# A change to a kernel

A Trainium2 kernel in raw Bass. Each change is traced through the code before it is run; then its result is given, and at the end why.

## The inputs

From the reference program:

~~~python
D_MODEL = 1024
BATCH = 1
SEQ = 256
DEPTH = 2
NORM_EPS = 1e-6
GLA_HEADS = 4
GLA_DV = D_MODEL // 8
GLA_DK = GLA_DV // 2
GLA_LOWRANK = 16
GLA_TAU = 16.0
GLA_CHUNK = 64
NSA_HEADS = 8
NSA_KV_GROUPS = 2
NSA_HEAD_DIM = D_MODEL // 16
CMP_BLOCK = 32
CMP_STRIDE = 16
CMP_HIDDEN = 4 * NSA_HEAD_DIM
SEL_BLOCK = 64
N_SELECT = 8
WINDOW = 512
Q_BLOCK = 128
D_INNER = 2 * D_MODEL
SSM_HEAD_DIM = 64
SSM_HEADS = D_INNER // SSM_HEAD_DIM
SSM_GROUPS = 4
SSM_STATE = 128
CONV_K = 4
SSM_CHUNK = 64
CONV_CH = D_INNER + 2 * SSM_GROUPS * SSM_STATE
FFN_DENSE = ((8 * D_MODEL // 3 + 127) // 128) * 128
N_EXPERTS = 8
TOP_K = 2
FFN_EXPERT = 7 * D_MODEL // 2
N_EVEN = (DEPTH + 1) // 2
N_ODD = DEPTH // 2
HYB_SPLITS = (GLA_HEADS * GLA_DK, GLA_HEADS * GLA_DK, GLA_HEADS * GLA_DV, GLA_LOWRANK, GLA_HEADS * GLA_DV,
              NSA_HEADS * NSA_HEAD_DIM, 6 * NSA_KV_GROUPS * NSA_HEAD_DIM, 3 * NSA_HEADS)
HYB_IN = sum(HYB_SPLITS)
SSM_SPLITS = (D_INNER, CONV_CH, SSM_HEADS)
def setup_inputs(seed=0):
    out = dict(first_inputs(seed))
    for name, value in second_inputs(seed + 1).items():
        if name != "x":
            out[name + "_2"] = value
    return out
def setup_inputs(seed=0):
    import zlib
    import numpy as np
    out = dict(_drawn_inputs(seed))
    spreads = {}
    factors = {'gla_gk_bias': 5.297,
     'nsa_cmp_pe': 4.675,
     'ssm_conv_b': 4.262,
     'ssm_d': 2.986,
     'pre_norm_gain_2': 2.835,
     'post_norm_gain_2': 3.711,
     'b_ada_2': 2.973}
    for name, (base, spread) in spreads.items():
        noise = np.random.default_rng([zlib.crc32(name.encode()), seed]).standard_normal(out[name].shape)
        drawn = base * np.exp(spread * noise) if base else spread * noise
        out[name] = __import__('jax').numpy.asarray(drawn.astype(out[name].dtype))
    for name, factor in factors.items():
        out[name] = (out[name] * factor).astype(out[name].dtype)
    return out
~~~

## The kernel

This version passes the check below. Parts that the changes do not touch are left out, as marked.

~~~python
import math
from collections import namedtuple
from contextlib import ExitStack, nullcontext
import numpy as np
import concourse.bass as bass
from concourse import mybir
F32 = mybir.dt.float32
F32R = mybir.dt.float32r
I32 = mybir.dt.int32
U32 = mybir.dt.uint32
ALU = mybir.AluOpType
ACT = mybir.ActivationFunctionType
# ... lines 13 to 24 left out
DENSE_TILES = 22
EXPERT_TILES = 28
N_EXP = 8
CAP = 128
NI = EXPERT_TILES // 2
# ... lines 30 to 33 left out
def const_layout():
    widths = [
        ("ident", 128), ("triu", 128), ("glam", 128), ("scanm", 256), ("dist", 512),
        ("cmpb", 240), ("cmpm", 240), ("dil", 512), ("caus", 512), ("iota", 8), ("freq", 8),
# ... lines 38 to 65 left out
    def when(self, name):
        return (None, 1) if self.known is None else self.known[name]
# ... lines 68 to 77 left out
class Banks:
    def __init__(self, k, turn=range(8), freed=None):
        self.k, self.turn, self.freed = k, list(turn), {} if freed is None else freed
    def only(self, *turn):
        return Banks(self.k, turn, self.freed)
# ... lines 83 to 87 left out
    def borrow(self, pe, name, *freed):
        self.hand(pe, self.turn[0], name, freed)
        return self.k.banks[self.turn[0]]
# ... lines 91 to 134 left out
class Kernel:
    def __init__(self, nc, ctx, d, out):
# ... lines 137 to 139 left out
        self.tick, self.when = self.ledger.tick, self.ledger.when
# ... lines 141 to 162 left out
        self.banks = [ctx.enter_context(nc.psum_tensor(f"ps{i}", [128, 512], F32)) for i in range(8)]
# ... lines 164 to 166 left out
        self.C = {n: self.cst[:, a:a + w] for n, (a, w) in CL.items()}
        self.V = {n: self.par[:, a:a + w] for n, (a, w) in PL.items()}
# ... lines 169 to 187 left out
    def start_over(self):
        self.banks_turn = Banks(self)
        self.back_banks = self.banks_turn
# ... lines 191 to 194 left out
class NormSpace:
    def __init__(self, arena):
        A = Space(arena)
        self.xn = A.get(NT, D)
        self.fulls = [A.get(4, 128) for _ in range(4)]
        self.end = A.at
class AttendSpace:
    def __init__(self, A, branches, n):
        self.p = [A.get(2, 256) for _ in range(n)]
        self.pT = [A.get(512) for _ in range(3)]
        self.mx = [A.get(2) for _ in range(4)]
        self.sums = [A.get(8) for _ in range(2 * branches)]
class HybridSpace:
    def __init__(self, k):
# ... lines 209 to 225 left out
        self.Sc = [A.get(2, 128) for _ in range(3)]
# ... lines 227 to 242 left out
class DenseSpace:
    def __init__(self, arena):
# ... lines 245 to 247 left out
        self.s = [A.get(2, T) for _ in range(2)]
class MambaSpace:
    def __init__(self, k):
        A, B = Space(k.arena), Space(k.macc)
        self.z = [A.get(NT, 512) for _ in range(2)]
        self.x = [A.get(NT, 512) for _ in range(3)]
# ... lines 254 to 259 left out
        self.raw = [A.get(T + 3) for _ in range(6)]
        self.cv = [A.get(T) for _ in range(6)]
        self.xd = [A.get(8, 64) for _ in range(2)]
        self.xe = A.get(8, 64)
        self.cbm = [A.get(128) for _ in range(2)]
        self.ys = [A.get(8, 64) for _ in range(2)]
# ... lines 266 to 269 left out
        self.Mt = [B.get(8, 128) for _ in range(2)]
        self.Sg = [B.get(512) for _ in range(2)]
        self.tmp = k.arena[:, HALF:2 * HALF].rearrange("p (a n) -> p a n", a=4)
        self.y = [[v[:, 4 * i:4 * i + 4, :] for v in pair] for pair in (k.rT, (k.hH, k.hL)) for i in range(2)]
class MoeSpace:
    def __init__(self, k):
# ... lines 276 to 280 left out
        self.lg, self.gt, self.sel, self.posm, self.over, self.m8 = (A.get(NT, 8) for _ in range(6))
        self.i8 = A.get(NT, 8).bitcast(U32)
        self.f8, self.wk, self.oh = (A.get(NT, 8) for _ in range(3))
        self.gate = A.get(D)
        after = A.at
        self.disp = [A.get(NT, CAP) for _ in range(2)]
        self.comb = [A.get(NT, CAP) for _ in range(2)]
        self.combT = [A.get(NT, 128) for _ in range(2)]
        self.hg = [[v[:, :, 128 * i:128 * i + 128] for v in (k.hH, k.hL)] for i in range(2)]
        self.act = [[v[:, i * 512:(i + 1) * 512].rearrange("p (k n) -> p k n", k=4) for v in (k.rH, k.rL)] for i in range(2)]
        self.s = [A.get(2, 256) for _ in range(3)]
        self.fulls = [A.get(4, 128) for _ in range(2)]
        self.y = [A.get(D) for _ in range(2)]
        A.at = after
        self.own = [A.get(HALF) for _ in range(2)]
        self.over_act = [A.get(4, T) for _ in range(2)]
        self.over_s = [A.get(2, T) for _ in range(2)]
class SecondSpace:
    def __init__(self, k):
        A = Space(k.arena)
        self.attend = AttendSpace(A, 1, 4)
        self.rt = [A.get(8, 8) for _ in range(4)]
# ... lines 303 to 313 left out
class Stream:
    def __init__(self, k):
# ... lines 316 to 329 left out
        us = units(DENSE_TILES)
        for u in range(-1, len(us)):
            if u + 1 < len(us):
                for j in range(us[u + 1][0] // 2, us[u + 1][0] // 2 + us[u + 1][1] // 2):
                    self.add_slots("dense_gu", d["dense_gu"], j, 1)
            if u >= 0:
                for q in range(us[u][1] // 2):
                    self.at["dense_down", us[u][0] // 2 + q] = len(self.halves)
# ... lines 338 to 396 left out
def split_vector(v, k, upto):
    while k.at_half["vector"] <= min(upto, len(k.stream.halves) - 1):
# ... lines 399 to 402 left out
        _, _, raw = landed(k, ("half", m))
# ... lines 404 to 413 left out
def mm(pe, out, a, b, start=True, stop=True):
    return pe.matmul(out, a, b, start=start, stop=stop, skip_group_check=True)
def turn(pe, k, out, in_, n=128):
    return pe.transpose(out, in_, k.C["ident"][0:n, 0:n])
# ... lines 418 to 429 left out
    S, tick, when = k.S, k.tick, k.when
# ... lines 431 to 434 left out
        n, part, before = (r // 2, r % 2, r - 2) if kind == "step" else (r - 2 * KD, 2, r - 1)
# ... lines 436 to 445 left out
        bank = k.banks[k.bank_of.get(f"mod{i}.sum", 0)]
# ... lines 447 to 452 left out
        bank = k.banks[k.bank_of.get(f"mod{i}.gates", 0)]
# ... lines 454 to 459 left out
def back_tensor(pe, k):
# ... lines 461 to 467 left out
    bank = k.back_banks.borrow(pe, f"mod{i}.{kind}" if kind == "sum" else f"mod{i}.gates", f"mod{i}.summed" if kind == "sum" else f"mod{i}.gated")
    pe.wait_ge(*k.when(steps))
    for j in range(lo, hi):
        last = mm(pe, bank[:, j:j + 1], k.macc[:, j * 128:(j + 1) * 128], k.C["ones"][:, 0:1])
    last.then_inc(*k.tick(k.S.mod_summed, f"mod{i}.sum" if kind == "sum" else f"mod{i}.gates"))
def back_steps(e, k, name, n, limit=None):
    step = back_tensor if name == "tensor" else back_vector
    for _ in range(n):
# ... lines 476 to 482 left out
    S, tick, when = k.S, k.tick, k.when
    v.wait_ge(*when(f"{name}.root"))
    v.reciprocal(y, t0).then_inc(*tick(S.vector_step, f"{name}.b"))
    v.wait_ge(*when(f"{name}.b"))
    v.tensor_tensor(t0, y, v2, ALU.mult).then_inc(*tick(S.vector_step, f"{name}.c"))
    v.wait_ge(*when(f"{name}.c"))
    v.tensor_tensor(t0, t0, y, ALU.mult).then_inc(*tick(S.vector_step, f"{name}.d"))
    v.wait_ge(*when(f"{name}.d"))
    v.tensor_scalar(t0, t0, -0.5, 1.5, ALU.mult, ALU.add).then_inc(*tick(S.vector_step, f"{name}.e"))
    v.wait_ge(*when(f"{name}.e"))
    v.tensor_tensor(y, y, t0, ALU.mult).then_inc(*tick(S.vector_step, f"{name}.y"))
    v.wait_ge(*when(f"{name}.y"))
# ... lines 495 to 502 stand in the diff
            bank = banks.take(pe, f"n{i}.{t}.{h}", f"n{i}.full{t}.{h}")
            for j in range(4):
                c = 4 * h + j
                last = turn(pe, k, bank[:, j * 128:(j + 1) * 128], k.norm_space.xn[:, t, c * 128:(c + 1) * 128])
            last.then_inc(*k.tick(k.S.norm_turned, f"n{i}.turn{t}.{h}"))
def norm_scalar(a, k, i):
    S, tick, when = k.S, k.tick, k.when
    fulls = k.norm_space.fulls
    for t in range(NT):
# ... lines 512 to 515 left out
        bank = k.banks[k.bank_of.get(f"n{i}.{t}.0", 0)]
# ... lines 517 to 525 left out
    S, tick, when = k.S, k.tick, k.when
# ... lines 527 to 538 left out
        bank = k.banks[k.bank_of.get(f"n{i}.{t}.1", 0)]
# ... lines 540 to 551 left out
def row_tensor(pe, k, name, cols, n, waits):
    for event in waits:
        pe.wait_ge(*k.when(event))
    for c in range(0, n, 4):
        bank = k.banks_turn.take(pe, f"{name}.{c}", f"{name}.copied{c}")
        for j in range(min(4, n - c)):
            last = mm(pe, bank[:, j * 128:(j + 1) * 128], cols[:, c + j:c + j + 1].broadcast_to([128, 128]), k.C["ident"])
# ... lines 559 to 562 left out
        bank = k.banks[k.bank_of.get(f"{name}.{c}", 0)]
        a.wait_ge(*k.when(f"{name}.row{c}"))
        a.activation(dst[:, c * 128:(c + m) * 128], bank[:, 0:m * 128], ACT.Copy).then_inc(*k.tick(k.S.row_copied, f"{name}.copied{c}"))
def gate_tensor(pe, k, name, i, banks):
    cols = k.mods[:, i, 16:24]
    pe.wait_ge(*k.when(f"mod{i}.gated"))
    for c in (0, 4):
        bank = banks.take(pe, f"{name}.gate.{c}", f"{name}.gate.copied{c}")
        for j in range(4):
            last = mm(pe, bank[:, j * 128:(j + 1) * 128], cols[:, c + j:c + j + 1].broadcast_to([128, 128]), k.C["ident"])
# ... lines 573 to 579 left out
def out_banks(pe, k, name, freed="squared"):
    for n in range(4):
        k.banks_turn.hand(pe, n, f"{name}.out{n}", (f"{name}.{freed}{n}",))
# ... lines 583 to 625 left out
            square(a, k, name, t, c, k.banks[k.bank_of.get(f"{name}.out{n}", 0)][:, :])
        if t == 0 and done:
            split_scalar(a, k, done - 1 - 2 + SPLITS)
def advance(live):
    live[:] = [track for track in live if next(track, track) is not track]
FEATURES = ("kv", "qb", "qk")
HYB_BACK = {"kv": 1, "qb": 1, "rest": 1, "qk": 1, "va": 1, "ra": 1}
def hybrid_tensor(pe, k):
    S, when = k.S, k.when
# ... lines 635 to 640 stand in the diff
    for name, width in HYB_ITEMS:
        m = k.stream.at["hyb", name]
        outs = [items.take(pe, f"{name}.{n}", *item_freed(name, n)) for n in range(2)]
        for q in range(4):
            w = [x.rearrange("p (k n) -> p k n", k=2) for x in half(pe, k, m + q)]
            for n in range(4 if name in FEATURES else 2):
                for kk in range(2):
                    c = 2 * q + kk
                    if name in FEATURES:
# ... lines 650 to 679 left out
def hybrid_scalar(a, k):
    S, tick, when, Y = k.S, k.tick, k.when, k.Y
# ... lines 682 to 684 left out
    for name, _ in HYB_ITEMS:
# ... lines 686 to 690 left out
        banks = [k.banks[k.bank_of.get(f"{name}.{n}", 0)] for n in range(2)]
# ... lines 692 to 716 left out
def hybrid_vector(v, k):
    S, tick, when, Y = k.S, k.tick, k.when, k.Y
# ... lines 719 to 721 left out
    for name, _ in HYB_ITEMS:
# ... lines 723 to 728 left out
        banks = [k.banks[k.bank_of.get(f"{name}.{n}", 0)] for n in range(2)]
# ... lines 730 to 757 left out
        bank = banks.take(pe, f"{name}.mix{c}", f"{name}.low{c}")
# ... lines 759 to 767 left out
        bank = k.banks[k.bank_of.get(f"{name}.mix{c}", 0)]
# ... lines 769 to 773 left out
        bank = k.banks[k.bank_of.get(f"{name}.mix{c}", 0)]
# ... lines 775 to 778 left out
def idle(n):
    for _ in range(n):
        yield
def gla_tensor(pe, k, banks, after):
    S, tick, when, Y = k.S, k.tick, k.when, k.Y
    bank = banks.take(pe, "gla.lr", "gla.lrT")
# ... lines 785 to 789 left out
    bank = banks.take(pe, "gla.z", "gla.z")
    pe.wait_ge(*when("gla.lrT"))
    for j in range(2):
        last = mm(pe, bank[:, j * 256:(j + 1) * 256], k.gkup[:, j * 128:(j + 1) * 128], Y.lrT[0:16, :])
    last.then_inc(*tick(S.gla_tensor, "gla.gates"))
    yield
    yield from idle(4)
    bank = banks.take(pe, "gla.ke", "gla.kem")
# ... lines 798 to 804 left out
    for t in range(NT):
        bank = banks.take(pe, f"gla.att{t}", f"gla.bounded{t}")
        for odd in range(2):
# ... lines 808 to 810 left out
            for q in range(2):
                last = mm(pe, bank[:, odd * 256 + q * 128:odd * 256 + (q + 1) * 128], Y.ka[hp, q, t * 128:(t + 1) * 128],
# ... lines 813 to 818 left out
    for t in range(NT):
        bank = banks.take(pe, f"gla.state{t}", f"gla.kept{t + 1}")
        for n in (2 * t, 2 * t + 1)[0:2 - t]:
# ... lines 822 to 824 left out
            for h in range(4):
                c = 256 * (n % 2) + (h // 2) * 128
                last = mm(pe, bank[64 * (h % 2):64 * (h % 2) + 64, c:c + 128], Y.kem[r, t, h * 64:(h + 1) * 64], Y.va[r, t, h * 128:(h + 1) * 128])
            last.then_inc(*tick(S.gla_tensor, "gla.first" if n == 0 else f"gla.stated{t}"))
        yield
    for t in range(NT):
        bank = banks.take(pe, f"gla.out{t}", f"gla.squared{4 * t + 3}")
        pe.wait_ge(*when(f"gla.masked{t}"))
        pe.wait_ge(*when("gla.kept0" if t == 0 else "gla.kept2"))
        for h in (0, 2, 1, 3):
# ... lines 835 to 838 left out
            last = mm(pe, bank[:, h * 128:(h + 1) * 128], Y.att[:, 2 * t + odd, q * 128:(q + 1) * 128], Y.va[:, t, h * 128:(h + 1) * 128], True, False)
            for s in range(2):
                n = 2 * t + s
                if n > 0:
                    last = mm(pe, bank[64 * s:64 * s + 64, h * 128:(h + 1) * 128], Y.qa[hp, q, n * 64:n * 64 + 64],
# ... lines 844 to 847 left out
    yield from idle(2)
    yield from mix_tensor(pe, k, "hyb", Y.mix, (0, 2), after, ("gla.done0", "gla.done1"))
def gla_scalar(a, k):
    S, tick, when, Y = k.S, k.tick, k.when, k.Y
    zf, lf = (x.rearrange("p j n -> p (j n)") for x in (Y.z, Y.la))
    yield from idle(2)
# ... lines 854 to 872 left out
    yield from idle(4)
    v8, t8 = k.st[:, 32:40], k.st[:, 48:56]
    for t in range(NT):
        bank = k.banks[k.bank_of.get(f"gla.out{t}", 0)]
# ... lines 877 to 887 left out
    yield from mix_scalar(a, k, "hyb", (0, 2))
def gla_vector(v, k):
    S, tick, when, Y = k.S, k.tick, k.when, k.Y
# ... lines 891 to 895 left out
    bank = k.banks[k.bank_of.get("gla.z", 0)]
# ... lines 897 to 909 left out
    for j in range(2):
        v.tensor_tensor_scan(Y.z[:, j, :], k.C["scanm"], Y.la[:, j, :], 0.0, ALU.mult, ALU.add).then_inc(*tick(S.gla_vector, "gla.scan"))
# ... lines 912 to 922 left out
    for t in range(NT):
        bank = k.banks[k.bank_of.get(f"gla.att{t}", 0)]
# ... lines 925 to 931 left out
        v.tensor_tensor(ab, ab, k.C["glam"].unsqueeze(1).broadcast_to([128, 4, 128]), ALU.mult).then_inc(*tick(S.gla_vector, f"gla.masked{t}"))
        yield
    for t in range(NT):
        bank = k.banks[k.bank_of.get(f"gla.state{t}", 0)]
# ... lines 936 to 947 left out
    yield from idle(2)
# ... lines 949 to 964 left out
    yield from mix_vector(v, k, "hyb", (0, 2))
# ... lines 966 to 968 left out
def compressed_tensor(pe, k, banks):
    S, tick, when, Y = k.S, k.tick, k.when, k.Y
    yield
    flat = banks.take(pe, "cmp.flat", "cmp.flat")
    for j in range(2):
        pe.wait_ge(*when(f"cmp.win{j}"))
        for q in range(4):
# ... lines 976 to 978 left out
            for m in range(4):
                last = mm(pe, flat[0:30, j * 256:(j + 1) * 256], Y.win[:, 4 * q + m, :], wv[:, m, :], q == 0 and m == 0, q == 3 and m == 3)
            last.then_inc(*tick(S.cmp_tensor, f"cmp.used{j}.{q}"))
            yield
    bank = banks.take(pe, "cmp.hid", "cmp.hid")
# ... lines 984 to 987 left out
    yield from idle(2)
    bank = banks.take(pe, "cmp.kv", "cmp.kcT", "cmp.vcm")
    pe.wait_ge(*when("cmp.gelu"))
    for g in range(2):
        for h in range(2):
            last = mm(pe, bank[64 * g:64 * g + 64, 0:15], k.cmp2[:, 0, h, :], Y.hid[:, h, 15 * g:15 * g + 15], h == 0, h == 1)
    for h in range(2):
        last = mm(pe, bank[0:120, 64:128], Y.four[:, h, :], k.cmp2[:, 1, h, :], h == 0, h == 1)
    last.then_inc(*tick(S.cmp_tensor, "cmp.valued"))
    yield
    bank = banks.take(pe, "cmp.s", "cmp.biased")
    pe.wait_ge(*when("cmp.kcT"))
    for g in range(2):
# ... lines 1001 to 1003 left out
        for t in range(NT):
            for h in range(4):
                c = 120 * t + 15 * (4 * g + h)
                last = mm(pe, bank[:, c:c + 15], Y.qb[hp, h, t * 128:(t + 1) * 128], Y.kcT[hp, :])
        last.then_inc(*tick(S.cmp_tensor, f"cmp.scored{g}"))
    yield
    yield from idle(2)
    bank = banks.take(pe, "cmp.p", "cmp.moved")
# ... lines 1012 to 1017 left out
    for t in range(NT):
        bank = banks.take(pe, f"cmp.o{t}", f"cmp.done{t}")
        pe.wait_ge(*when("cmp.moved"))
        mm(pe, bank[:, :], Y.pcT[0:120, t, :], Y.vcm[0:120, :, :].rearrange("p h n -> p (h n)")).then_inc(*tick(S.cmp_tensor, f"cmp.summed{t}"))
# ... lines 1022 to 1024 left out
    yield from gate_tensor(pe, k, "hyb", 0, banks)
def compressed_scalar(a, k):
    S, tick, when, Y = k.S, k.tick, k.when, k.Y
    yield from idle(8)
# ... lines 1029 to 1035 left out
    yield from idle(3)
# ... lines 1037 to 1044 left out
    yield from idle(3)
    yield from gate_scalar(a, k, "hyb", Y.gate)
def compressed_vector(v, k):
    S, tick, when, Y = k.S, k.tick, k.when, k.Y
# ... lines 1049 to 1065 left out
    bank = k.banks[k.bank_of.get("cmp.hid", 0)]
# ... lines 1067 to 1087 left out
    bank = k.banks[k.bank_of.get("cmp.kv", 0)]
    v.wait_ge(*when("cmp.valued"))
    v.tensor_copy(Y.kcT, bank[:, 0:15]).then_inc(*tick(S.cmp_vector, "cmp.kcT"))
    v.tensor_tensor(Y.vcm[0:120, :, :], bank[0:120, 64:128].unsqueeze(1).broadcast_to([120, 8, 64]),
                    k.C["heads"][0:120, :].unsqueeze(2).broadcast_to([120, 8, 64]), ALU.mult).then_inc(*tick(S.cmp_vector, "cmp.vcm"))
# ... lines 1093 to 1097 left out
    v.tensor_tensor(pf, k.banks[k.bank_of.get("cmp.s", 0)][:, 0:240], k.C["cmpb"], ALU.add).then_inc(*tick(S.cmp_vector, "cmp.biased"))
# ... lines 1099 to 1105 left out
    v.tensor_tensor(pf, pf, k.C["cmpm"], ALU.mult).then_inc(*tick(S.cmp_vector, "cmp.kept"))
# ... lines 1107 to 1131 left out
def attend_tensor(pe, k, name, A, branches, pairs, qT, kT, val, banks, held):
    S, tick, when = k.S, k.tick, k.when
    work = attend_work(branches)
    for i in range(len(work) + 4):
        if i < len(work):
# ... lines 1137 to 1139 left out
            for j in range(2):
                h = pairs[g][j]
                last = mm(pe, bank[:, j * 256:j * 256 + nk], qT(h)[:, t * 128:(t + 1) * 128], kT(b, h)[:, 0:nk])
# ... lines 1143 to 1153 left out
        if 0 <= i - 4:
# ... lines 1155 to 1159 left out
            for j in range(2):
                for s in range(t + 1):
                    c, h = j * (t + 1) + s, pairs[g][j]
                    last = mm(pe, k.banks[held[t]][:, h * 64:(h + 1) * 64], A.pT[n % 3][:, c * 128:(c + 1) * 128], val(b, h, s), s == 0, s == t)
            last.then_inc(*tick(S.att_valued, f"{name}.valued{n}"))
        yield
def attend_scalar(a, k, name, A, branches, pairs, before=None):
    S, tick, when = k.S, k.tick, k.when
# ... lines 1168 to 1189 left out
def attend_vector(v, k, name, A, branches, pairs, table, slope, finish, before=None):
    S, tick, when = k.S, k.tick, k.when
# ... lines 1192 to 1223 left out
def hybrid_attend_tensor(pe, k, banks):
    Y, when = k.Y, k.when
# ... lines 1226 to 1235 left out
    yield from mix_tensor(pe, k, "hyb", Y.mix, (4, 6), banks, ("nsa.done1.0", "nsa.done1.1"))
def hybrid_attend_scalar(a, k):
    yield from attend_scalar(a, k, "nsa", k.Y.attend, 2, NSA_PAIRS)
    yield from mix_scalar(a, k, "hyb", (4, 6))
def hybrid_attend_vector(v, k):
    S, tick, when, Y = k.S, k.tick, k.when, k.Y
# ... lines 1242 to 1254 left out
    yield from attend_vector(v, k, "nsa", Y.attend, 2, NSA_PAIRS, k.C["dist"], lambda h: 2.0 ** (-(h + 1)), finish)
    yield from mix_vector(v, k, "hyb", (4, 6))
def dense_tensor(pe, k):
    S, tick, when = k.S, k.tick, k.when
    norm_tensor(pe, k, 1, k.banks_turn.only(4, 5, 6, 7))
    turns = k.back_banks = k.banks_turn.only(4, 5, 6, 7)
# ... lines 1261 to 1266 left out
    us, tail = units(DENSE_TILES), []
    for u in range(-1, len(us)):
        if u + 1 < len(us):
            for it in range(us[u + 1][1] // 2):
                j = us[u + 1][0] // 2 + it
                outs = [turns.take(pe, f"up{j}.{q}", f"up{j}.gated{q}") for q in range(2)]
                for part in range(4):
                    hi, lo = (x.rearrange("p (k n) -> p k n", k=2) for x in half(pe, k, k.stream.at["dense_gu", j] + part))
                    for q in range(2):
                        for r in range(2):
                            c = 256 * r + 128 * q
                            for kk in range(2):
                                n = 2 * part + kk
                                last = mm3(pe, outs[q][:, 256 * r:256 * r + 256], [x[:, kk, c:c + 128] for x in (hi, lo)],
                                           [x[:, n, :] for x in (k.hH, k.hL)], n == 0 and r == 0, n == 7)
                    last.then_inc(k.S.half_used, 1)
# ... lines 1283 to 1288 stand in the diff
                if f + kk >= DENSE_TILES - 4:
                    tail.append((m, acts[u % 2], kk))
                    continue
                w = half(pe, k, m)
                for t in range(NT):
                    last = out_product(pe, k, w, acts[u % 2], kk, t, f + kk == 0, False)
                last.then_inc(k.S.half_used, 1)
                if kk % 2 == 0:
                    back_steps(pe, k, "tensor", 1, BACK_PAUSE)
    out_tail(pe, k, "ffn", tail)
def up_scalar(a, k, j):
    S, tick, when = k.S, k.tick, k.when
# ... lines 1301 to 1303 left out
        bank = k.banks[k.bank_of.get(f"up{j}.{q}", 0)]
# ... lines 1305 to 1315 left out
    S, tick, when = k.S, k.tick, k.when
    for q in range(2):
        n = 2 * j + q
        bank = k.banks[k.bank_of.get(f"up{j}.{q}", 0)]
# ... lines 1320 to 1328 left out
def dense_scalar(a, k):
    norm_scalar(a, k, 1)
    row_scalar(a, k, "ffn.gate", k.F.gate, 8)
    us = units(DENSE_TILES)
    done = 0
    for u in range(-1, len(us)):
        if u + 1 < len(us):
            for it in range(us[u + 1][1] // 2):
                j = us[u + 1][0] // 2 + it
# ... lines 1338 to 1342 left out
        if u >= 0:
            f, nt = us[u]
# ... lines 1345 to 1352 left out
def dense_vector(v, k):
    norm_vector(v, k, 1, "hyb")
    back_until(v, k, "vector", 1, "gates")
    us = units(DENSE_TILES)
    done = 0
    for u in range(-1, len(us)):
        if u + 1 < len(us):
            for it in range(us[u + 1][1] // 2):
                j = us[u + 1][0] // 2 + it
# ... lines 1362 to 1367 left out
        if u >= 0:
            f, nt = us[u]
# ... lines 1370 to 1372 left out
                split_vector(v, k, k.stream.at["dense_down", f // 2 + kk // 2] + kk % 2 + SPLITS)
                if kk % 2 == 0:
                    back_steps(v, k, "vector", 1, BACK_PAUSE)
                if kk == 0 and done < DENSE_TILES // 2 and k.stream.at["dense_gu", done] < k.stream.at["dense_down", f // 2]:
                    up_vector(v, k, done)
                    done += 1
    add_vector(v, k, "ffn", k.stream.first["ssm"], k.F.gate, ("ffn.gate.copied4",), k.F.tmp)
def scan_starts(j, q):
    return j == 0 and q == 1
def mamba_tensor(pe, k):
# ... lines 1383 to 1388 stand in the diff
    back_until(pe, k, "tensor", 2, "gates")
    live = [time_tensor(pe, k, beside), gate_tensor(pe, k, "ssm", 2, beside)]
    advance(live)
    for j in SSM_ORDER:
        m = k.stream.at["ssm", j]
        outs = [halves.take(pe, f"ssm{j}.{n}", f"ssm{j}.moved{n}") for n in range(2)]
        for q in range(4):
            hi, lo = (x.rearrange("p (k n) -> p k n", k=2) for x in half(pe, k, m + q))
            for n in range(4 if j >= 4 else 2):
# ... lines 1398 to 1409 left out
            if scan_starts(j, q):
                live.append(scan_tensor(pe, k, beside))
        if j >= 4:
            live.append(conv_tensor(pe, k, j, beside))
# ... lines 1414 to 1430 left out
    S, tick, when, M = k.S, k.tick, k.when, k.M
# ... lines 1432 to 1455 left out
    S, tick, when, M = k.S, k.tick, k.when, k.M
# ... lines 1457 to 1481 left out
    add_vector(v, k, "ssm", m + 16, M.gate, ("ssm.gate.copied4",), M.tmp)
def time_tensor(pe, k, banks):
    S, tick, when, M = k.S, k.tick, k.when, k.M
    bank = banks.take(pe, "dt", "dt.in")
    pe.wait_ge(*when("dtw.low"))
    for t in range(NT):
        o = bank[:, 64 * t:64 * t + 64]
        for c in range(KD):
            mm(pe, o, k.hH[:, c, t * 128:(t + 1) * 128], k.dtw3[:, c, :], c == 0, False)
# ... lines 1491 to 1496 stand in the diff
        mm(pe, bank[:, t * 32:(t + 1) * 32], k.C["triu"], M.a[:, t, :])
    mm(pe, bank[:, 64:96], k.C["ones"], M.a[:, 0, :]).then_inc(*tick(S.dt_tensor, "dt.cum"))
    yield
    yield
def time_scalar(a, k):
    S, tick, when, M = k.S, k.tick, k.when, k.M
    a.wait_ge(*when("dt.abs"))
    a.activation(M.sp2, M.sp2, ACT.Exp, scale=-1.0).then_inc(*tick(S.dt_scalar, "dt.exp"))
# ... lines 1505 to 1512 stand in the diff
    yield
def time_vector(v, k):
    S, tick, when, M = k.S, k.tick, k.when, k.M
    bv = k.banks[k.bank_of.get("dt", 0)][:, 0:128].rearrange("p (t n) -> p t n", t=2)
    v.wait_ge(*when("dt.mm"))
    v.tensor_tensor(M.sp, bv[:, :, 0:32], k.rows32[:, 0, :].unsqueeze(1).broadcast_to([128, NT, 32]), ALU.add).then_inc(*tick(S.dt_vector, "dt.bias"))
    v.wait_ge(*when("dt.bias"))
    v.tensor_tensor(M.sp, M.sp, bv[:, :, 32:64], ALU.add).then_inc(*tick(S.dt_vector, "dt.in"))
    v.wait_ge(*when("dt.in"))
    v.tensor_scalar(M.sp2, M.sp, -1.0, None, ALU.mult).then_inc(*tick(S.dt_vector, "dt.minus"))
    v.wait_ge(*when("dt.minus"))
    v.tensor_tensor(M.sp2, M.sp, M.sp2, ALU.max).then_inc(*tick(S.dt_vector, "dt.abs"))
    yield
    v.wait_ge(*when("dt.ea"))
    v.scalar_tensor_tensor(out=M.dtb, in0=M.sp, scalar=0.0, in1=M.sp2, op0=ALU.max, op1=ALU.add).then_inc(*tick(S.dt_vector, "dt.dt"))
# ... lines 1528 to 1533 stand in the diff
    v.wait_ge(*when("dt.sums"))
    v.tensor_tensor(M.dte, bank[:, 64:96], M.cum[:, 0, :], ALU.subtract).then_inc(*tick(S.dt_vector, "dt.toend"))
    yield
    yield
    v.wait_ge(*when("dt.dte"))
    v.tensor_tensor(M.dte, M.dte, M.dtb[:, 0, :], ALU.mult).then_inc(*tick(S.dt_vector, "dt.weights"))
def z_scalar(a, k, j):
    a.wait_ge(k.S.half_used, k.stream.at["ssm", j] + 4)
    if j >= 2:
# ... lines 1543 to 1550 left out
    S, tick, when = k.S, k.tick, k.when
# ... lines 1552 to 1561 left out
    S, tick, when, M = k.S, k.tick, k.when, k.M
# ... lines 1563 to 1566 left out
        bank = k.banks[k.bank_of.get(f"ssm{j}.{q // 2}", 0)][:, 256 * (q % 2):256 * (q % 2) + 256]
# ... lines 1568 to 1572 left out
        a.activation(conv_slot(k, f), bank, ACT.Identity, bias=k.V["convb"][:, f:f + 1],
                     scale=cw[:, f, 3:4]).then_inc(*tick(S.conv_in, f"ssm{j}.moved{q // 2}"))
# ... lines 1575 to 1593 left out
    S, tick, when, M = k.S, k.tick, k.when, k.M
# ... lines 1595 to 1613 left out
def scan_tensor(pe, k, banks):
    S, tick, when, M = k.S, k.tick, k.when, k.M
    for s in range(SCAN_STEPS):
        r, i, p, g = scan_pieces(s)
        if i is not None and r < 2:
            bank = banks.take(pe, f"ssd{i}.run{r}", f"ssd{i}.arg{r}")
            pe.wait_ge(*when("dt.a"))
            for n in range(4):
                h = 8 * (i // 2) + 4 * r + n
                last = mm(pe, bank[:, n * 128:(n + 1) * 128], M.a[:, i % 2, h:h + 1].broadcast_to([128, 128]), k.C["triu"])
            last.then_inc(*tick(S.ssd_run, f"ssd{i}.ran{r}"))
        if i is not None and r == 1:
# ... lines 1626 to 1628 left out
            mm(pe, bank[:, 0:128], M.BC[:, i // 2, rows], M.BC[:, 4 + i // 2, rows]).then_inc(*tick(S.ssd_run, f"ssd{i}.crossed"))
        if p is not None and r == 0:
            bank = banks.take(pe, f"ssd{p}.y", f"ssd{p}.taken")
            pe.wait_ge(*when(f"ssd{p}.masked"))
            for n in range(8):
                last = mm(pe, bank[:, n * 64:(n + 1) * 64], M.Mt[p % 2][:, n, :], M.xd[p % 2][:, n, :])
            last.then_inc(*tick(S.ssd_summed, f"ssd{p}.summed"))
        if p is not None and r == 1 and p % 2 == 0:
# ... lines 1637 to 1639 left out
            mm(pe, bank[:, :], M.Bm[:, p // 2, :], M.xe.rearrange("p r n -> p (r n)")).then_inc(*tick(S.ssd_mixed, f"ssd{p}.stated"))
        if p is not None and r == 2 and p % 2 == 1:
            bank = banks.take(pe, f"ssd{p}.off", f"ssd{p}.carried")
            pe.wait_ge(*when(f"ssd{p - 1}.kept"))
            mm(pe, bank[:, :], M.BC[:, 4 + p // 2, 128:256], M.Sg[p // 2 % 2]).then_inc(*tick(S.ssd_mixed, f"ssd{p}.read"))
        if g is not None and r >= 2:
            bank = banks.take(pe, f"y{g}.T{r - 2}", f"y{g}.low{r - 2}")
            pe.wait_ge(*when(f"y{g}.diag"))
            for j in range(2):
                for t in range(NT):
                    f = 2 * (r - 2) + j
                    last = mm(pe, bank[:, j * 256 + t * 128:j * 256 + (t + 1) * 128], M.x[g % 3][:, t, f * 128:(f + 1) * 128], M.diag[:, t, :])
# ... lines 1652 to 1654 left out
    S, tick, when, M = k.S, k.tick, k.when, k.M
# ... lines 1656 to 1682 left out
def scan_vector(v, k):
    S, tick, when, M = k.S, k.tick, k.when, k.M
    for s in range(SCAN_STEPS):
# ... lines 1686 to 1698 left out
        if i is not None and r == 1:
            v.wait_ge(*when(f"ssd{i}.crossed"))
            v.tensor_tensor(M.cbm[t], k.banks[k.bank_of.get(f"ssd{i}.cb", 0)][:, 0:128], k.C["triu"], ALU.mult).then_inc(*tick(S.ssd_scaled, f"ssd{i}.cb"))
# ... lines 1702 to 1739 left out
        if g is not None and r == 1:
# ... lines 1741 to 1743 left out
            for n in range(NT):
                v.tensor_scalar(M.diag[:, n, :], k.C["ident"], M.ss[:, 2 * g + n:2 * g + n + 1], None, ALU.mult).then_inc(*tick(S.ssd_normed, f"y{g}.diag"))
# ... lines 1746 to 1753 left out
def moe_tensor(pe, k):
    S, tick, when, E = k.S, k.tick, k.when, k.E
    norm_tensor(pe, k, 3, k.banks_turn.only(4, 5, 6, 7))
    row_tensor(pe, k, "moe.gate", k.mods[:, 3, 16:24], 8, ("mod3.gated",))
    router_tensor(pe, k)
    gather_now_tensor(pe, k, 0)
    live = [gather_tensor(pe, k, 0)]
    while live:
        advance(live)
    held = k.banks_turn.hold(2)
    for c in range(2):
        k.banks_turn.hand(pe, held[c], f"moe.down{c}", (f"y{N_EXP - 1}.{c}",))
    n_items = N_EXP * NI
    for q in range(n_items + 2):
# ... lines 1768 to 1773 stand in the diff
                w = [x.rearrange("p (k n) -> p k n", k=2) for x in half(pe, k, k.stream.at["moe_gu", q] + part)]
                for kk in range(2):
                    c = 2 * part + kk
                    last = mm3(pe, bank[:, :], [x[:, c, :] for x in E.hg[e % 2]], [x[:, kk, :] for x in w], c == 0, c == 7)
                last.then_inc(k.S.half_used, 1)
                advance(live)
        if 1 <= q <= n_items:
            flip_tensor(pe, k, q - 1)
        if q % 2 == 1 and q >= 3:
            u = (q - 3) // 2
            ee, r = u // 7, u % 7
# ... lines 1785 to 1790 stand in the diff
                for c in range(2):
                    last = mm3(pe, k.banks[held[c]][:, :], [x[:, kk, :] for x in E.act[u % 2]], [x[:, 512 * c:512 * c + 512] for x in w],
                               r == 0 and kk == 0, r == 6 and kk == 3)
                last.then_inc(k.S.half_used, 1)
                advance(live)
        if it == 8 and e + 1 < N_EXP:
            gather_now_tensor(pe, k, e + 1)
# ... lines 1798 to 1803 stand in the diff
    stage_end(pe, k, "tensor")
    k.over_fence = 3 * k.at_stage["tensor"]
    over_tensor(pe, k)
def moe_scalar(a, k):
    S, tick, when, E = k.S, k.tick, k.when, k.E
    norm_scalar(a, k, 3)
    row_scalar(a, k, "moe.gate", E.gate, 8)
    router_scalar(a, k)
    live = [gather_scalar(a, k, 0)]
    while live:
        advance(live)
    n_items = N_EXP * NI
    for q in range(n_items + 2):
        e, it = q // NI, q % NI
        if q < n_items:
# ... lines 1819 to 1822 left out
        if 1 <= q <= n_items:
# ... lines 1824 to 1832 left out
        while q >= n_items - 1 and live:
# ... lines 1834 to 1841 left out
def moe_vector(v, k):
    S, tick, when, E = k.S, k.tick, k.when, k.E
# ... lines 1844 to 1849 left out
    n_items = N_EXP * NI
    for q in range(n_items + 2):
        e, it = q // NI, q % NI
        if q < n_items:
# ... lines 1854 to 1857 left out
        if 1 <= q <= n_items:
# ... lines 1859 to 1871 left out
        while q >= n_items - 1 and live:
            advance(live)
    for t in range(NT):
        for _ in scatter_vector(v, k, N_EXP - 1, t):
# ... lines 1876 to 1887 left out
def router_tensor(pe, k):
    S, tick, when, E = k.S, k.tick, k.when, k.E
    bank = k.banks_turn.take(pe, "route", "route.lg")
    pe.wait_ge(*when("row3.low"))
    for n in range(4):
        pe.wait_ge(*when(f"n3.low{n // 2}.{n % 2}"))
    for t in range(NT):
        rows = slice(t * 128, (t + 1) * 128)
        o = bank[:, 16 * t:16 * t + 16]
        for c in range(KD):
            mm(pe, o, k.hH[:, c, rows], k.row3[:, c, :], c == 0, False)
# ... lines 1899 to 1904 stand in the diff
    mm(pe, bank[:, 8:16], k.C["ones"], E.sel[:, 0, :], False, True).then_inc(*tick(S.route_tensor, "route.before"))
    bank = k.banks_turn.take(pe, "many", "route.flag")
    pe.wait_ge(*when("route.many"))
    mm(pe, bank[:, 0:1], k.C["ones"], E.wk[:, 0, 5:6]).then_inc(*tick(S.route_tensor, "route.over"))
def router_scalar(a, k):
    a.wait_ge(*k.when("route.diff"))
    a.activation(k.E.wk[:, :, 1:2], k.E.wk[:, :, 0:1], ACT.Exp).then_inc(*k.tick(k.S.route_scalar, "route.exp"))
def router_vector(v, k):
    S, tick, when, E = k.S, k.tick, k.when, k.E
    bv = k.banks[k.bank_of.get("route", 0)][:, 0:32].rearrange("p (t n) -> p t n", t=2)
# ... lines 1915 to 1929 left out
    for t in range(NT):
        v.tensor_scalar(E.oh[:, t, :], k.C["iota"], E.f8[:, t, 1:2], None, ALU.is_equal).then_inc(*tick(S.route_vector, "route.hot"))
        v.tensor_scalar(E.sel[:, t, :], k.C["iota"], E.f8[:, t, 0:1], None, ALU.is_equal).then_inc(*tick(S.route_vector, "route.hot"))
# ... lines 1933 to 1946 left out
    bank = k.banks[k.bank_of.get("place", 0)]
# ... lines 1948 to 1960 left out
def masks_vector(v, k, e):
    S, tick, when, E = k.S, k.tick, k.when, k.E
# ... lines 1963 to 1965 left out
    for t in range(NT):
        v.tensor_scalar(E.disp[e % 2][:, t, :], k.C["iotac"], E.posm[:, t, e:e + 1], None, ALU.is_equal).then_inc(*tick(S.masked, f"disp{e}"))
    for t in range(NT):
        v.tensor_scalar(E.comb[e % 2][:, t, :], k.C["iotac"], E.posm[:, t, e:e + 1], E.gt[:, t, e:e + 1], ALU.is_equal,
                        ALU.mult).then_inc(*tick(S.masked, f"comb{e}"))
def gather_now_tensor(pe, k, e):
    S, tick, when, E = k.S, k.tick, k.when, k.E
    pe.wait_ge(*when(f"disp{e}"))
    for q in range(2):
        bank = k.banks_turn.take(pe, f"hg{e}.{q}", f"hg{e}.full{q}")
        for j in range(4):
            c = 4 * q + j
            for t in range(NT):
                last = mm(pe, bank[:, j * CAP:(j + 1) * CAP], E.xn[:, t, c * 128:(c + 1) * 128], E.disp[e % 2][:, t, :], t == 0, t == 1)
        last.then_inc(*tick(S.gathered, f"hg{e}.half{q}" if q == 0 else f"hg{e}.gathered"))
def gather_tensor(pe, k, e):
    bank = k.banks_turn.take(pe, f"gates{e}", f"gates{e}.moved")
# ... lines 1983 to 1988 left out
    S, tick, when, E = k.S, k.tick, k.when, k.E
# ... lines 1990 to 1992 left out
        bank = k.banks[k.bank_of.get(f"hg{e}.{q}", 0)]
# ... lines 1994 to 2013 left out
    S, tick, when, E = k.S, k.tick, k.when, k.E
# ... lines 2015 to 2034 left out
def flip_tensor(pe, k, q):
    bank = k.banks_turn.take(pe, f"flip{q}", f"flip{q}.low")
# ... lines 2037 to 2056 left out
    S, tick, when, E = k.S, k.tick, k.when, k.E
# ... lines 2058 to 2063 left out
    S, tick, when, E = k.S, k.tick, k.when, k.E
# ... lines 2065 to 2069 left out
def scatter_tensor(pe, k, e, t):
    S, tick, when, E = k.S, k.tick, k.when, k.E
    pe.wait_ge(*when(f"gates{e}.moved"))
    for c in range(2):
        bank = k.banks_turn.take(pe, f"sc{e}.{t}.{c}", f"sc{e}.{t}.added{c}")
        pe.wait_ge(*when(f"y{e}.{c}"))
        mm(pe, bank[:, :], E.combT[e % 2][:, t, :], E.y[e % 2][:, c * 512:(c + 1) * 512]).then_inc(*tick(S.scattered, f"sc{e}.{t}.spread{c}"))
def scatter_vector(v, k, e, t):
    S, tick, when, E = k.S, k.tick, k.when, k.E
# ... lines 2079 to 2085 left out
def over_sync(sp, k):
# ... lines 2087 to 2089 left out
    with sp.If(value > 0):
        for e in range(N_EXP):
            for n, (_, src) in enumerate(over_pieces(d, e)):
# ... lines 2093 to 2105 left out
def over_tensor(pe, k):
    S, tick, when, E = k.S, k.tick, k.when, k.E
    value = pe.value_load(k.flag[0:1, 0:1], min_val=0, max_val=2 * T)
    with pe.If(value > 0):
# ... lines 2110 to 2115 left out
        for e in range(N_EXP):
            for n, ((kind, i, h), _) in enumerate(over_pieces(k.d, e)):
# ... lines 2118 to 2120 left out
                if kind == "up":
# ... lines 2122 to 2124 left out
                    for q in range(2):
                        bank = k.banks[4 + 2 * (i % 2) + q]
                        for r in range(2):
                            for kk in range(4):
                                last = mm(pe, bank[:, 256 * r:256 * r + 256], wv[:, kk, 256 * r + 128 * q:256 * r + 128 * q + 128],
                                          E.hx[:, 4 * h + kk, :], h == 0 and kk == 0 and r == 0, h == 1 and kk == 3)
                else:
# ... lines 2132 to 2135 left out
                    for kk in range(2):
                        for b in range(4):
                            t, cc = b // 2, b % 2
                            last = mm(pe, k.banks[b][:, :], E.over_act[i % 2][:, 2 * h + kk, t * 128:(t + 1) * 128],
# ... lines 2140 to 2143 left out
    S, tick, when, E = k.S, k.tick, k.when, k.E
# ... lines 2145 to 2156 left out
    S, tick, when, E = k.S, k.tick, k.when, k.E
# ... lines 2158 to 2198 left out
    S, tick, when = k.S, k.tick, k.when
# ... lines 2200 to 2213 left out
def rope_vector(v, k):
    S, tick, when = k.S, k.tick, k.when
# ... lines 2216 to 2219 left out
    for t in range(NT):
        v.tensor_scalar(k.csn[:, 0, t, :], k.C["freq"], pf[:, t:t + 1], None, ALU.mult).then_inc(*tick(S.rope_ready, "rope.angle"))
    v.wait_ge(*when("rope.angle"))
    v.tensor_scalar(kf, af, INV_2PI, MAGIC, ALU.mult, ALU.add).then_inc(*tick(S.rope_ready, "rope.turns"))
    v.wait_ge(*when("rope.turns"))
# ... lines 2225 to 2242 left out
def second_tensor(pe, k, l):
    S, tick, when, N = k.S, k.tick, k.when, k.N
    halves, beside = k.banks_turn.only(0, 1, 2, 3), k.banks_turn.only(6, 7)
    k.back_banks = beside
    norm_tensor(pe, k, 4 + l, k.banks_turn.only(4, 5, 6, 7))
    live = []
    for part in range(2):
        for i in range(4):
# ... lines 2251 to 2259 left out
            else:
                for q in range(4):
                    for t in range(NT):
                        last = second_product(pe, k, m, q, t, outs[t])
                    last.then_inc(k.S.half_used, 1)
                    advance(live)
                    back_steps(pe, k, "tensor", 1)
            if part == 1 and i == 0:
                back_until(pe, k, "tensor", 4 + l, "gates")
                live.append(gate_tensor(pe, k, f"s{l}", 4 + l, beside))
            if i == 1:
# ... lines 2271 to 2276 stand in the diff
        for t in range(NT):
            last = out_product(pe, k, w, k.rT, c, t, c == 0, False)
        last.then_inc(S.half_used, 1)
        advance(live)
# ... lines 2281 to 2286 stand in the diff
    hi, lo = (x.rearrange("p (k n) -> p k n", k=2) for x in half(pe, k, m + q))
    for kk in range(2):
        c = 2 * q + kk
        last = mm3(pe, out[:, :], [x[:, c, t * 128:(t + 1) * 128] for x in (k.hH, k.hL)], [x[:, kk, :] for x in (hi, lo)], c == 0, c == 7)
    return last
def second_attend_tensor(pe, k, l, part, banks):
    S, tick, when, N = k.S, k.tick, k.when, k.N
    name = f"s{l}.{part}"
    for i in range(2):
# ... lines 2296 to 2307 left out
    yield from attend_tensor(pe, k, name, N.attend, 1, SECOND_PAIRS, lambda h: N.qT[64 * (h % 2):64 * (h % 2) + 64, h // 2, :],
# ... lines 2309 to 2312 left out
        bank = banks.take(pe, f"s{l}.mix{c}", f"s{l}.low{c}")
# ... lines 2314 to 2319 left out
    S, tick, when, N = k.S, k.tick, k.when, k.N
# ... lines 2321 to 2361 left out
def second_attend_scalar(a, k, l, part):
    S, tick, when, N = k.S, k.tick, k.when, k.N
# ... lines 2364 to 2369 left out
    yield from attend_scalar(a, k, name, N.attend, 1, SECOND_PAIRS, f"s{l}.0" if part else None)
# ... lines 2371 to 2376 left out
    S, tick, when, N = k.S, k.tick, k.when, k.N
# ... lines 2378 to 2427 left out
    S, tick, when, N = k.S, k.tick, k.when, k.N
# ... lines 2429 to 2442 left out
def second_attend_vector(v, k, l, part):
    S, tick, when, N = k.S, k.tick, k.when, k.N
# ... lines 2445 to 2463 left out
        v.tensor_tensor(N.mix[:, t, 512 * part:512 * part + 512], N.fs.rearrange("p h n -> p (h n)"), N.g[:, t, :],
                        ALU.mult).then_inc(*tick(S.att_done, f"{name}.done{t}"))
    yield from attend_vector(v, k, name, N.attend, 1, SECOND_PAIRS, k.C["dil"] if part == 0 else k.C["caus"], lambda h: 1.0, finish,
                             f"s{l}.0" if part else None)
    for c in (4 * part, 4 * part + 2):
        v.wait_ge(*when(f"s{l}.high{c}"))
        v.tensor_tensor(k.rT[1][:, c:c + 2, :], k.banks[k.bank_of.get(f"s{l}.mix{c}", 0)][:, :].rearrange("p (a b) -> p a b", a=2),
                        k.rT[0][:, c:c + 2, :], ALU.subtract).then_inc(*tick(S.mix_split, f"s{l}.low{c}"))
        yield
# ... lines 2473 to 2478 stand in the diff
    mamba_tensor(pe, k)
    moe_tensor(pe, k)
    final_tensor(pe, k)
    for l in range(2):
        second_tensor(pe, k, l)
def on_vector(v, k):
    S, tick, when = k.S, k.tick, k.when
    ex, sc = k.st[:, 0:16], k.st[:, 16:32]
    v.wait_ge(S.params_landed, 16)
# ... lines 2488 to 2507 left out
    S, tick, when = k.S, k.tick, k.when
# ... lines 2509 to 2542 left out
def constants():
# ... lines 2544 to 2549 left out
    put("ident", np.eye(128))
# ... lines 2551 to 2565 left out
    put("dil", np.where(cnt > 0, np.log(np.maximum(cnt, 1)), NEG))
# ... lines 2567 to 2591 left out
def layout(i):
    g = {k: np.asarray(v) for k, v in i.items()}
# ... lines 2594 to 2638 left out
    return {n: np.ascontiguousarray(v) for n, v in a.items()}
def kernel(**inputs):
    import concourse.bacc as _bacc
    from concourse import mybir as _mybir
    from concourse.bass_utils import run_bass_kernel_spmd as _run
    nc = _bacc.Bacc("TRN2", target_bir_lowering=False, num_devices=1)
    laid = layout(inputs)
    arrays = {f"in_{n}": a for n, a in laid.items()}
    d = {n: nc.dram_tensor(f"in_{n}", a.shape, _mybir.dt.from_np(a.dtype), kind="ExternalInput").ap() for n, a in laid.items()}
# ... lines 2648 to 2652 left out
~~~

## The check

Each version is built for the chip and then run in the instruction-level simulator with its race detector on. The run must end, and the outputs must be finite and agree with the reference within bounds. A version can fail by a data race, a semaphore race, a deadlock, NaN or inf, wrong values, a read of memory that it has not written, or a refusal by the build. The simulator fills memory that was never written with NaN and refuses most reads of bytes that still belong to an earlier tile.

## Change 1, to the kernel above

~~~diff
--- before.py
+++ after.py
@@ -495,8 +495,14 @@
 def root_scalar(a, k, name, t0, v2):
     a.wait_ge(*k.when(f"{name}.mean"))
     a.activation(t0, v2, ACT.Sqrt).then_inc(*k.tick(k.S.norm_rooted, f"{name}.root"))
+def fill(pe, k, banks, n):
+    bank = banks.borrow(pe, "fill")
+    for _ in range(n):
+        mm(pe, bank[:, :], k.C["ident"], k.C["dil"])
+NORM_FILL = (3, 6, 8, 6, 14, 10)
 def norm_tensor(pe, k, i, banks):
     back_until(pe, k, "tensor", i, "sum")
+    fill(pe, k, banks, NORM_FILL[i])
     for t in range(NT):
         pe.wait_ge(*k.when(f"n{i}.x{t}"))
         for h in range(2):
@@ -635,6 +641,7 @@
     norm_tensor(pe, k, 0, k.banks_turn.only(4, 5, 6, 7))
     items, linear, pairs, one = (k.banks_turn.only(*n) for n in ((0, 1, 2), (3,), (5, 6), (7,)))
     k.back_banks = linear
+    fill(pe, k, items, 5)
     for n in range(4):
         pe.wait_ge(*when(f"n0.low{n // 2}.{n % 2}"))
     live = []
@@ -1283,6 +1290,8 @@
                     back_steps(pe, k, "tensor", 1, BACK_PAUSE)
         if u >= 0:
             f, nt = us[u]
+            if u == len(us) - 1:
+                fill(pe, k, turns, 2)
             pe.wait_ge(*when(f"act{f + nt - 1}.low"))
             for kk in range(nt):
                 m = k.stream.at["dense_down", f // 2 + kk // 2] + kk % 2
@@ -1383,6 +1392,7 @@
     S, tick, when, M = k.S, k.tick, k.when, k.M
     halves, beside = k.banks_turn.only(0, 1, 2, 3), k.banks_turn.only(4, 5, 6, 7)
     norm_tensor(pe, k, 2, beside)
+    fill(pe, k, beside, 3)
     for t in range(NT):
         pe.wait_ge(*when(f"n2.low{t}.1"))
     k.back_banks = beside
@@ -1491,6 +1501,7 @@
             last = mm(pe, o[:, 0:32], k.hL[:, c, t * 128:(t + 1) * 128], k.dtw3[:, c, 0:32], False, c == 7)
     last.then_inc(*tick(S.dt_tensor, "dt.mm"))
     yield
+    yield
     bank = banks.take(pe, "cum", "dt.toend")
     pe.wait_ge(*when("dt.a"))
     for t in range(NT):
@@ -1505,8 +1516,7 @@
     a.wait_ge(*when("dt.exp"))
     a.activation(M.sp2, M.sp2, ACT.Ln, bias=1.0).then_inc(*tick(S.dt_scalar, "dt.ln"))
     a.activation(M.dte, k.rows32[:, 1, :], ACT.Exp).then_inc(*tick(S.dt_scalar, "dt.ea"))
-    yield
-    yield
+    yield from idle(3)
     a.wait_ge(*when("dt.toend"))
     a.activation(M.dte, M.dte, ACT.Exp).then_inc(*tick(S.dt_scalar, "dt.dte"))
     a.activation(M.ecum, M.cum[:, 1, :], ACT.Exp).then_inc(*tick(S.dt_scalar, "dt.ecum"))
@@ -1528,6 +1538,7 @@
     v.wait_ge(*when("dt.dt"))
     v.scalar_tensor_tensor(out=M.a, in0=M.dtb, scalar=-1.0, in1=M.dte.unsqueeze(1).broadcast_to([128, NT, 32]), op0=ALU.mult,
                            op1=ALU.mult).then_inc(*tick(S.dt_vector, "dt.a"))
+    yield
     bank = k.banks[k.bank_of.get("cum", 0)]
     v.wait_ge(*when("dt.cum"))
     v.tensor_copy(M.cum, bank[:, 0:64].rearrange("p (a b) -> p a b", a=2)).then_inc(*tick(S.dt_vector, "dt.sums"))
@@ -1768,6 +1779,8 @@
         e, it = q // NI, q % NI
         if q < n_items:
             bank = k.banks_turn.take(pe, f"up{q}", f"gated{q}")
+            if q == 0:
+                fill(pe, k, k.banks_turn, 3)
             if it == 0:
                 pe.wait_ge(*when(f"hg{e}.low1"))
             for part in range(4):
@@ -1785,6 +1798,8 @@
             if r == 0 and ee > 0:
                 for c in range(2):
                     pe.wait_ge(*when(f"y{ee - 1}.{c}"))
+            if q == n_items + 1:
+                fill(pe, k, k.banks_turn, 3)
             pe.wait_ge(*when(f"flip{2 * u + 1}.low"))
             for kk in range(4):
                 w = half(pe, k, k.stream.at["moe_down", u] + kk)
@@ -1798,6 +1813,7 @@
             live.append(gather_tensor(pe, k, e + 1))
         if it in (3, 6) and 1 <= e < N_EXP:
             scatter_tensor(pe, k, e - 1, it // 3 - 1)
+    fill(pe, k, k.banks_turn, 3)
     for t in range(NT):
         scatter_tensor(pe, k, N_EXP - 1, t)
     k.banks_turn.give(held)
@@ -1899,6 +1915,7 @@
             last = mm(pe, o[:, 0:8], k.hL[:, c, rows], k.row3[:, c, 0:8], False, c == 7)
     last.then_inc(*tick(S.route_tensor, "route.logits"))
     bank = k.banks_turn.take(pe, "place", "route.place")
+    fill(pe, k, k.banks_turn, 3)
     pe.wait_ge(*when("route.sel"))
     mm(pe, bank[:, 0:8], k.C["striu"], E.sel[:, 0, :])
     mm(pe, bank[:, 8:16], k.C["striu"], E.sel[:, 1, :], True, False)
@@ -2271,6 +2288,7 @@
                 live.append(second_attend_tensor(pe, k, l, part, beside))
     out_banks(pe, k, f"s{l}", "squared" if l == 0 else "added")
     m = k.stream.first[f"second_out{l}"]
+    fill(pe, k, k.banks_turn.only(0), 3)
     pe.wait_ge(*when(f"s{l}.low2"))
     for c in range(4):
         w = half(pe, k, m + c)
@@ -2281,6 +2299,7 @@
         advance(live)
     while live:
         advance(live)
+    fill(pe, k, k.banks_turn.only(4), 2)
     pe.wait_ge(*when(f"s{l}.low6"))
     out_tail(pe, k, f"s{l}", [(m + c, k.rT, c) for c in range(4, 8)])
 def second_product(pe, k, m, q, t, out):
@@ -2473,6 +2492,8 @@
 def on_tensor(pe, k):
     pe.wait_ge(k.S.params_landed, 16)
     pe.wait_ge(k.S.start_landed, 80)
+    pe.wait_ge(*k.when("mod0.step10"))
+    fill(pe, k, k.banks_turn, 5)
     back_until(pe, k, "tensor", 0, "sum")
     hybrid_tensor(pe, k)
     dense_tensor(pe, k)
~~~

### Trace

1. The hunks in order:
 - `fill` is added. It borrows `banks.turn[0]` under the name "fill" with no freed events, then issues n matmuls of ident by dil over that bank. `NORM_FILL` has 6 entries, and `norm_tensor` calls `fill`.
 - Hybrid: 5 on `items` (bank 0 first).
 - Dense: 2 on `turns` (banks 4 to 7) at the last unit.
 - Mamba: 3 on `beside` (4 to 7).
 - `time_tensor`, `time_scalar`, `time_vector`: one more yield each.
 - MoE: 3 at q == 0, 3 at q == n_items + 1, 3 before the last scatters. Router: 3 after taking "place".
 - Second layers: 3 on `only(0)` after `out_banks`, 2 on `only(4)` before the tail.
 - `on_tensor`: a wait on "mod0.step10", then 5 on `banks_turn`.

2. Operand legality. `k.C["ident"]` is a [128,128] slice and `k.C["dil"]` a [128,512] slice of `cst` in SBUF. The output is `bank[:, :]` of `nc.psum_tensor(f"ps{i}", [128, 512], F32)`, which is 2 KiB per partition. The Trainium skill's PSUM page allows one matmul 512 fp32 columns in one bank, so the size fits exactly. `start=True` restarts the bank's accumulation; the next user must also start its own group. `params_landed` and `start_landed` are awaited before the first fill. Which of them covers `cst` is in left-out lines; the same tensor holds the ones and ident that the old code used at this point.

3. Indices. `norm_tensor` is called with i = 0, 1, 2, 3 and 4 + l for l = 0, 1, so 0 to 5. `NORM_FILL` has six entries, so no index is out of range.

4. What does a borrow do? `borrow` runs `self.hand(pe, self.turn[0], name, freed)`. The body of `hand` is left out. Its contract shows in its callers: `take(pe, "gla.lr", "gla.lrT")` names, as freed, the event of the consumer of that very use. `out_banks` names `squared{n}` for the use `out{n}`, and `only` passes `self.freed` on, so all views share one record. The PE needs the previous use's freed events before overwriting a bank, and `hand` is the only place where a caller such as `out_banks` or `back_tensor` could get that wait. So `hand` waits for the events stored for the bank and stores the new ones. For "fill" the new ones are empty.

5. Is an empty record safe after a fill? No other engine reads the fill's result. The next user of the bank is the PE again, and the PSUM page says matmuls start and complete in program order. The old reader was awaited by the fill. This closes for banks whose previous use has ended.

6. Startup and hybrid. The first fill takes bank 0, which is unowned. The mod sum may then borrow bank 0 through `back_banks = banks_turn` with freed `mod0.summed`. The later fill on `items` waits on that, which the vector can reach without further PE work because the norm already needed the modulation. "mod0.step10" is a vector step; its tick is left out, and the names `step` and `mod{i}` appear in the printed parts.

7. Norm and mamba fills: bank 4 of `only(4, 5, 6, 7)`. Its previous owners belong to the preceding layer or to `back_tensor`, and all their PE work is already issued. Their freed events need nothing later on the PE in the printed lines.

8. Dense, last unit. `turns` rotates over four banks, two per j. Does `turn[0]` wait on something not yet produced? The waits are `up{j}.gated{q}` of issued products, or a back step's `summed`/`gated` event. The products' events are already implied by the next line, `act{f + nt - 1}.low`. A back step's event comes from the matching `back_steps(v, ...)` in the previous unit. This closes on those lines.

9. Time generators. PE: mm, yield, new yield, cum. Vector: dt.a, new yield, then `dt.cum`. Scalar: ea, three idles instead of two, then `dt.toend`. Vector `dt.toend` comes one turn later, scalar `dt.dte` likewise, and vector's `dt.dte` wait has two more yields as before. No cycle arises here.

10. Router and MoE. After `take("place")` the fill borrows the new `turn[0]`. Does it hit "place" itself? At q == 0, `up0` is taken first in the same way. If `take` rotates, as its use for alternate banks requires, the fill meets another bank. The two held banks were removed by `hold(2)` and returned by `give(held)` after the last scatters. The q == n_items + 1 fill and the one before the last scatters wait at most on readers of already issued PE work. No fault is found.

11. Second layers, first fill:
 `out_banks(pe, k, f"s{l}", "squared" if l == 0 else "added")`
 `fill(pe, k, k.banks_turn.only(0), 3)`
 For l = 0, `out_banks` hands banks 0, 1, 2, 3 with freed `s0.squared0` to `s0.squared3`. The record for bank 0 now reads `("s0.squared0",)`. `only(0)` shares that record, so `borrow` calls `hand(pe, 0, "fill", ())` and the PE waits for `s0.squared0`.
 Who ticks it? It frees `s0.out0`: the scalar's `square(a, k, name, t, c, k.banks[k.bank_of.get(f"{name}.out{n}", 0)])` is passed that output bank and comes after the output is finished. That output is written by `out_product(pe, k, w, k.rT, c, t, c == 0, False)` and `out_tail`, both behind the fill on the same PE queue.

12. Could the wait be satisfied early? The event name is specific to s0, and `when` returns the count for that name. The scalar cannot reach it before the output is complete; the output needs `c == 0` products, which follow the stuck wait. PE waits for scalar, scalar waits for PE: a cycle with no timing in it. For l = 1 the same holds with `s1.added0`. Had `hand` not waited, the empty record would drop the freed event of bank 0, which is worse; but that contradicts step 4.

13. Second fill, `only(4)`: bank 4 belongs to the norm or to the attend tracks, and `while live: advance(live)` has issued them all. Their readers precede `s{l}.low6`. No cycle here.

14. Weighing. The other fills borrow banks whose previous use is complete or completes without later PE work. The fill after `out_banks` borrows a bank that was handed out two lines earlier and has not been written yet, so it waits on that use's own release. This is certain on every schedule, provided the left-out `hand` waits as its callers need. The forecast is a deadlock at the first second layer's output product.

Verdict before the run: it deadlocks (chance of passing: 10 in 100).

### Result

The version deadlocked.

~~~text
DeadlockException: Deadlock detected!
simulate(): machine quiescent with 28 timeline(s) still parked — deadlock:
  core 0 I-15680: parked on SemWait { wait: SyncWait { sync_type: semaphore, id: 118, ant_name: Some("squared"), wait_mode: sem_ge_imm, wait_value: Some(25), wait_reg: None }, receive_overhead_ns: 29 }
  core 0 I-21710: parked on SemWait { wait: SyncWait { sync_type: semaphore, id: 108, ant_name: Some("half_rounded"), wait_mode: sem_ge_imm, wait_value: Some(865), wait_reg: None }, receive_overhead_ns: 7 }
  core 0 I-26984: parked on SemWait { wait: SyncWait { sync_type: semaphore, id: 110, ant_name: Some("half_used"), wait_mode: sem_ge_imm, wait_value: Some(859), wait_reg: None }, receive_overhead_ns: 8 }
[cut]
~~~

## Trying a fix

Step 11 found this fault: one parked timeline waits for `squared` (id 118) to reach 25, which fits the wait for `s0.squared0` in the fill of `second_tensor`. The `half_rounded` 865 and `half_used` 859 waits belong to other timelines; the message is cut after three of 28.

~~~diff
--- before.py
+++ after.py
@@ -2287,7 +2287,7 @@
             if i == 1:
                 live.append(second_attend_tensor(pe, k, l, part, beside))
+    fill(pe, k, k.banks_turn.only(0), 3)
     out_banks(pe, k, f"s{l}", "squared" if l == 0 else "added")
     m = k.stream.first[f"second_out{l}"]
-    fill(pe, k, k.banks_turn.only(0), 3)
     pe.wait_ge(*when(f"s{l}.low2"))
     for c in range(4):
~~~

Before `out_banks`, the record of bank 0 still names the readers of the last projection product, so `fill` waits for what `out_banks` had to await anyway. `out_banks` then records the release events of the output after the fill. No wait or tick is added for either layer. The remaining risk is a second fault that the deadlock hid, such as the fill on bank 4, whose earlier attention use stands in left-out lines; the chance is high. Chance of passing: 88 in 100.

The patched version passed the check.

The run confirms that the order of the two calls was the fault and that the remaining fills pass beside it; the patched version was not run on a chip. The patch cures the fault and drops no fill. It gives up only the fill's place after the hand-overs of banks 1 to 3, whose waits now follow it. Naming bank 0's earlier readers guessed at left-out lines. No other printed place needs mending.

## Why change 1 failed

A hand-over waits for the release of the bank's previous use. A borrow of a bank must therefore not stand between the hand-over of that same bank and the matmuls that its release needs, when both run on one queue. The rule comes from the code, with the body of `hand` left out, and from the message. Before the change nothing borrowed bank 0 between `out_banks` and the output products.

A chip would hang too: the wait is an unsatisfiable semaphore wait, which the Trainium skill's page on debugging hangs names as a cause of kernel hangs.

The trace in hindsight. The forecast was right. Step 11 decided it, with step 12 closing the cycle.

Step 7 has a false detail: "Its previous owners belong to the preceding layer or to `back_tensor`" does not hold for the mamba fill. `norm_tensor(pe, k, 2, beside)` has just taken all four banks of `beside` for its own transposes, so `fill(pe, k, beside, 3)` waits for an `n2.full` event. Those transposes are already issued, so the step's conclusion stands.

Steps 4, 8, 10 and 13 rested on the unseen `hand`, `take` and `hold`. The deadlock supports step 4's inference, and the patched version, which keeps the other fills, settles the doubts in 8, 10 and 13 for the simulator.

To carry over. When a line borrows a bank from a shared hand-over record, check whether the bank was just promised to a use not yet issued on the same queue; the borrow then waits for a release that only later instructions can bring.
